# A change to a kernel

A Trainium2 kernel in raw Bass. Each change is traced through the code before it is run; then its result is given, and at the end why.

## The inputs

From the reference program:

~~~python
D_MODEL = 1024
BATCH = 1
SEQ = 256
DEPTH = 1
MIX_WIDTH = D_MODEL
POOL_WIDTH = MIX_WIDTH // 2
POOL_WINDOWS = (2, 4, 8, 16)
N_POOL_GROUPS = len(POOL_WINDOWS)
POOL_GROUP_WIDTH = POOL_WIDTH // N_POOL_GROUPS
ATTN_WIDTH = MIX_WIDTH - POOL_WIDTH
HEAD_DIM = 64
N_HEADS = ATTN_WIDTH // HEAD_DIM
IN_WIDTH = POOL_WIDTH + 3 * ATTN_WIDTH + N_HEADS
D_FF = 4 * D_MODEL
BLOCK_Q = 128
LN_EPS = 1e-5
NEG_INF = -1e30
ALPHA = float((2.0 * DEPTH) ** 0.25)
BETA = float((8.0 * DEPTH) ** -0.25)
DEPTH_2 = 2
N_MIXERS = 4
EPS = 1e-6
D_FF_2 = 2816
REL_BUCKETS = 32
REL_MAX_DIST = 2048
REL_HEADS = 8
A_HEADS = 8
A_HEAD_DIM = D_MODEL // A_HEADS
IDX_HEADS = 8
IDX_DIM = 64
TOPK_MAX = 256
Q_BLOCK = 128
A_SPLITS = (D_MODEL, 2 * D_MODEL, 3 * D_MODEL,
            3 * D_MODEL + IDX_HEADS * IDX_DIM,
            3 * D_MODEL + IDX_HEADS * IDX_DIM + IDX_DIM)
A_IN = 3 * D_MODEL + IDX_HEADS * IDX_DIM + IDX_DIM + IDX_HEADS
B_CHUNK = 128
B_HALF = 3 * D_MODEL
B_GROUPS = 8
def setup_inputs(seed=0):
    out = dict(first_inputs(seed))
    for name, value in second_inputs(seed + 1).items():
        if name != "x":
            out[name + "_2"] = value
    return out
def setup_inputs(seed=0):
    import zlib
    import numpy as np
    out = dict(_drawn_inputs(seed))
    spreads = {}
    factors = {'b_b_in_2': 3.995, 'b_ln_g_2': 3.398, 'b_ln_b_2': 8.0, 'b_b_sp_2': 3.303}
    for name, (base, spread) in spreads.items():
        noise = np.random.default_rng([zlib.crc32(name.encode()), seed]).standard_normal(out[name].shape)
        drawn = base * np.exp(spread * noise) if base else spread * noise
        out[name] = __import__('jax').numpy.asarray(drawn.astype(out[name].dtype))
    for name, factor in factors.items():
        out[name] = (out[name] * factor).astype(out[name].dtype)
    return out
~~~

## The kernel

This version passes the check below. Parts that the changes do not touch are left out, as marked.

~~~python
from collections import namedtuple
from contextlib import ExitStack
import numpy as np
import concourse.bass as bass
from concourse import mybir
F32 = mybir.dt.float32
F32R = mybir.dt.float32r
ACT = mybir.ActivationFunctionType
ALU = mybir.AluOpType
AX_X = mybir.AxisListType.X
P = 128
SEQ = 256
TT = SEQ // P
D = 1024
KD = D // P
N = 512
SLAB = 2048
RAW = 3
RING = 6
VW = 1024
VRING = 2
WIDTH = 512
HEADS = 8
DH1, DH2 = 64, 128
# ... lines 25 to 36 left out
FIRST_GATE = 12
def column_slabs(w, cols):
    part = w[:, cols].reshape(2, 4, P, N)
# ... lines 40 to 46 left out
def fused_slabs(up, down, width, chunks, cols):
    rows = row_slabs(down).reshape(chunks, width // 256, P, SLAB)
# ... lines 49 to 57 left out
    def upto(self, end):
        while self.next < min(end, self.total):
            self.one(self.next)
            self.next += 1
def spread(ap, dims):
    return bass.AP(tensor=ap.tensor, offset=ap.offset, ap=[ap.ap[0]] + dims)
Fused = namedtuple("Fused", "chunks tiles rows s lead start up down gated")
Unit = namedtuple("Unit", "kind m i last to factor wait")
def fused_shape(first, end, chunks, tiles):
    rows = tiles // 2
# ... lines 68 to 74 left out
def build(nc, dr):
    with ExitStack() as ctx:
        def sb(name, shape, dt=F32):
            return ctx.enter_context(nc.sbuf_tensor(name, shape, dt))
        def also(name, shape, words):
            return nc.alloc_sbuf_tensor_at(name, shape, F32, offset=nc.sbuf_base - 4 * words)
        def sem(name):
            return ctx.enter_context(nc.semaphore(name))
        def stage(name, signals, first=0, count=0):
            return namedtuple(name, "first end " + signals)(
                first, first + count, *[sem(f"{name}_{s}") for s in signals.split()])
# ... lines 86 to 88 left out
        vec = sb("vec", [P, VRING, VW])
        h = sb("h", [P, TT, D])
        xt = sb("xt", [P, 2, KD, SEQ], F32R)
# ... lines 92 to 94 left out
        htf = also("htf", [P, 2048], 2048)
        rb = sb("rb", [P, SEQ])
        bspb = sb("bspb", [P, 8, P])
        reg = sb("reg", [P, 7168])
        idr = sb("idr", [P, P], F32R)
        idf = sb("idf", [P, P])
        causal = sb("causal", [P, P])
        st = sb("st", [P, 264])
        acc = ctx.enter_context(nc.psum_tensor("acc", [P, 4, N], F32))
        mm = ctx.enter_context(nc.psum_tensor("mm", [P, 2, N], F32))
        tp = ctx.enter_context(nc.psum_tensor("tp", [P, 2, N], F32))
        SQ, RSTD, VAR, MV, BN, WI, PSC, BF, LRSTD = 0, 2, 4, 6, 10, 82, 106, 110, 166
        GAIN, BU = 192, 240
        CQ, MX, NEG, RS, REC, HALF, TOP = 112, 128, 132, 168, 148, 152, 156
        U1, V1, QT1, KT1, CF, NCF, GZ, GE = 0, 1024, 2048, 3072, 4096, 4352, 4608, 4864
# ... lines 110 to 114 left out
        vec_loaded = [sem(f"vec_loaded{i}") for i in range(VRING)]
        hi_done, lo_done, slab_used = sem("hi_done"), sem("lo_done"), sem("slab_used")
        const_loaded, half_set, idr_ready = sem("const_loaded"), sem("half_set"), sem("idr_ready")
# ... lines 118 to 128 left out
        PROJ = "unit_ready evac"
        ATT = ("sc_ready bias_ready p_ready tp_ready pt_ready pv_ready att_ready "
# ... lines 131 to 141 left out
            return Norm(order, 4 * i, TT * max(i - 1, 0), max(i - 1, 0), gain, split_to, *norm_sems)
        at = [0]
        def slabs(n):
# ... lines 145 to 152 stand in the diff
        mlp = stage("mlp", "unit_ready crossed evac hid_ready hi_ready ht_ready acc_ready", **slabs(4 * (DFF1 // 512)))
        l1 = stage("l1", LAYER)
        ffa = stage("ffa", FUSED, **slabs(3 * (DFF2 // 256)))
        a_in = stage("a_in", PROJ, **slabs(15))
        idx = stage("idx", "rel_ready relu_ready rel_used wi_copied wi_turned")
        att2 = stage("att2", ATT)
# ... lines 159 to 169 left out
        n0, n1, n2, n3, n4, n5, n6, n7 = (norm_stage(i, order, end) for i, (order, end) in enumerate((
# ... lines 171 to 187 left out
        IN_UNITS = unit_list(w_in, [("tokens", V1, N, None), ("wide", 0, 0, None), ("turned", QT1, N, DH1 ** -0.5),
# ... lines 189 to 195 left out
        GATE_UNIT = 2
        QI_UNIT = 4
        INDEX_AFTER = {4: 0, 5: 1, 8: 2, 9: 3}
        SELECT_AFTER = {6: (0, 0), 7: (0, 1), 9: (1, 0), 10: (1, 1)}
# ... lines 200 to 209 stand in the diff
            return ap.rearrange("p (i n) -> p i n", i=4)
        def place_of(g):
            return N * g if GROUPS[g][0] == 0 else 0
        def key_blocks(g):
            return sum(t + 1 for t, _ in GROUPS[:g])
        def xn_tile(t):
            return hid[:, :] if t == 0 else reg[:, 0:D]
        def acc_done(eng, src, ready, last):
            if last:
                eng.wait_ge(slab_used, src.end)
            else:
                eng.wait_ge(src.acc_ready, ready)
        def unit_done(eng, stg, f, c, i):
            if i == 0:
                eng.wait_ge(stg.unit_ready, c + 1)
# ... lines 225 to 272 left out
        def _(pq):
            def load_vec(v, free, count):
                if free is not None:
                    pq.wait_ge(free, count)
                src = dr["vectors"][v]
                pq.dma_start(vec[:, v % VRING, :],
                             bass.AP(tensor=src.tensor, offset=src.offset, ap=[[0, P], [1, VW]]))\
                  .then_inc(vec_loaded[v % VRING], 16)
            steps = [0]
            def power(n, value, eps, t, ready, base=0, to=LRSTD):
                pq.wait_ge(ready, base + t + 1)
                steps[0] += 1
                nc.gpsimd.tensor_scalar(st[:, VAR + t:VAR + t + 1], st[:, value:value + 1], eps, None,
                                        ALU.add).then_inc(pool_step, 1)
# ... lines 287 to 293 left out
            pq.dma_start(idf[:, :], dr["identity"]).then_inc(const_loaded, 16)
            pq.dma_start(causal[:, :], dr["causal"]).then_inc(const_loaded, 16)
            for place, name in ((reg[0:BUCKETS, BUCK:BUCK + DISTS], "buckets"),
# ... lines 297 to 299 left out
                                (st[0:HEADS, BF:BF + 1], "b_f"),
                                (st[:, GAIN:GAIN + 48], "gains"),
                                (st[:, BU:BU + 24], "bias_u")):
                pq.dma_start(place, dr[name]).then_inc(small_loaded, 16)
            nc.gpsimd.memset(st[:, HALF:HALF + 1], -0.5).then_inc(half_set, 1)
# ... lines 305 to 317 stand in the diff
            load_vec(2, n0.sum_ready, n0.groups + 4)
            load_vec(3, n0.sum_ready, n0.groups + 4)
            pq.wait_ge(table_stored, 16)
            table, tables = dr["table"], dr["tables"]
            pq.dma_start(tables, bass.AP(tensor=table.tensor, offset=table.offset,
                                         ap=[[0, P], [1, HEADS * DISTS]])).then_inc(tables_stored, 16)
# ... lines 324 to 350 left out
            rows = dr["vectors"][FIRST_GATE]
# ... lines 352 to 375 left out
        def _(act):
# ... lines 377 to 386 left out
            def xt_hi(n, g):
                j, t = n.order[g]
                act.wait_ge(n.tp_ready, n.groups + g + 1)
                to, src = xt[:, 0, 4 * j:4 * j + 4, t * P:(t + 1) * P], by_head(acc[:, 2 * t + j, :])
                if n.gain is None:
                    ins = nc.scalar.activation(to, src, ACT.Copy)
                else:
                    for k in range(4):
                        at = n.gain + 4 * j + k
                        ins = nc.scalar.activation(to[:, k, :], src[:, k, :], ACT.Copy, scale=st[:, at:at + 1])
                ins.then_inc(n.hi_ready, 1)
            def square(n, t):
# ... lines 399 to 401 left out
                nc.scalar.activation(reg[:, JUNK:JUNK + D], h[:, t, :], ACT.Square,
                                     scale=D ** -0.5, accum_out=st[:, SQ + t:SQ + t + 1])\
# ... lines 404 to 420 left out
            def fused(stg, f, n, gate):
                def crossed(c, i):
# ... lines 423 to 425 left out
                    pair = pair_of(stg, i)
                    nc.scalar.activation(halves_of(unit_buf(c, i)), pair[:, :, SEQ:N], ACT.Copy)\
                      .then_inc(stg.crossed, 1)
                def hidden_hi(c, i):
                    act.wait_ge(stg.hid_ready, 2 * c + i + 1)
                    if f.gated:
                        to, src = ht[:, c % 2, 0, i, :], unit_buf(c, i)[:, 0:SEQ]
                    else:
                        to = ht[:, c % 2, 0, 2 * i:2 * i + 2, :].rearrange("p q n -> p (q n)")
                        src = unit_buf(c, i)
                    nc.scalar.activation(to, src, ACT.Copy).then_inc(stg.hi_ready, 1)
# ... lines 437 to 461 left out
            def silu_gate(stg):
                def gate(c, i):
                    act.wait_ge(stg.scaled, 2 * c + i + 1)
# ... lines 465 to 467 left out
            def gelu_gate(c, i):
                for b in range(2):
                    act.wait_ge(mixb.scaled, 4 * c + 2 * i + b + 1)
# ... lines 471 to 483 stand in the diff
                            hid[:, place_of(g) + i * keys:place_of(g) + (i + 1) * keys],
                            s[:, i, :], ACT.Exp, bias=st[:, n:n + 1],
                            accum_out=st[:, r:r + 1])
                    ins.then_inc(a.p_ready, 1)
                def turned(g):
                    if g >= 2:
                        act.wait_ge(a.pv_ready, g)
                    for kb in range(GROUPS[g][0] + 1):
                        n = key_blocks(g) + kb
                        act.wait_ge(a.tp_ready, n + 1)
                        nc.scalar.activation(ptf[:, place_of(g) + kb * N:place_of(g) + (kb + 1) * N],
                                             tp[:, n % 2, :], ACT.Copy).then_inc(a.pt_ready, 1)
# ... lines 496 to 515 stand in the diff
                splits.upto(end + RING - 1)
                to_xt(1)
                splits.upto(end + RING)
            for i, ks in enumerate(PIECES[0:3]):
                act.dma_start(x_piece(ks), x_piece(ks, dr["x_turned"])).then_inc(piece_loaded[i], 16)
            for i, ks in enumerate(PIECES):
                act.wait_ge(piece_loaded[i], 32)
                nc.scalar.activation(x_part(0, ks), x_piece(ks), ACT.Copy).then_inc(x_hi, 1)
# ... lines 524 to 531 left out
            act.wait_ge(const_loaded, 32)
            nc.scalar.activation(idr[:, :], idf[:, :], ACT.Copy).then_inc(idr_ready, 1)
            for n, u in enumerate(IN_UNITS):
                if n == GATE_UNIT + 2:
                    z, e = reg[0:HEADS, GZ:GZ + SEQ], reg[0:HEADS, GE:GE + SEQ]
                    act.wait_ge(gates.z_ready, 1)
                    nc.scalar.activation(e, z, ACT.Abs).then_inc(gates.abs_ready, 1)
                    act.wait_ge(gates.abs_ready, 1)
# ... lines 540 to 554 stand in the diff
            norm(n1)
            fused(ffa, f_ffa, n1, silu_gate(ffa))
            norm(n2)
            def relus(g):
# ... lines 559 to 561 left out
                keys = 4 * P * (GROUPS[g][0] + 1)
                nc.scalar.activation(by_head(hlf[:, g % 2, 0:keys]), scores_of(g), ACT.Relu, scale=DI ** -0.5)\
                  .then_inc(idx.relu_ready, 1)
            for n, u in enumerate(A_UNITS[:-2]):
                splits.upto(u.m + (RING if n < LAST_A - 3 else 2))
                if n == 1:
# ... lines 568 to 574 stand in the diff
            fused(ffc, f_ffc, n4, silu_gate(ffc))
            norm(n5)
            for n, u in enumerate(B_UNITS):
                splits.upto(u.m + RING)
# ... lines 579 to 581 left out
                act.wait_ge(b_in.evac, n + 1)
# ... lines 583 to 587 left out
            act.wait_ge(n7.sq_ready, n7.tiles + 1)
            for j, to, done in ((0, VAR + 1, first_sum), (1, SQ + 1, n7.sq_ready)):
                act.wait_ge(n7.sum_ready, n7.groups + j + 3)
                nc.scalar.activation(reg[:, JUNK + j * N:JUNK + (j + 1) * N], h[:, 1, j * N:(j + 1) * N], ACT.Square,
                                     scale=D ** -0.5, accum_out=st[:, to:to + 1]).then_inc(done, 1)
            act.wait_ge(product_ready, 1)
            act.wait_ge(n7.rstd_ready, n7.tiles + 2)
            x = xn_tile(1)[:, N:D]
            nc.scalar.activation(x, x, ACT.Copy, scale=st[:, RSTD + 1:RSTD + 2]).then_inc(xn_ready_act, 1)
        @block.vector
        def _(dve):
            steps = [0]
            def step(ins):
                steps[0] += 1
                ins.then_inc(vector_step, 1)
                dve.wait_ge(vector_step, steps[0])
            def lo(m):
                dve.wait_ge(hi_done, m + 1)
                nc.vector.tensor_tensor(wlo[:, m % RING, :], raw[:, m % RAW, :], whi[:, m % RING, :],
                                        ALU.subtract).then_inc(lo_done, 1)
# ... lines 608 to 653 left out
            def xt_lo(n, g):
# ... lines 655 to 657 left out
                to, hi = xt[:, 1, place[0], place[1]], xt[:, 0, place[0], place[1]]
# ... lines 659 to 661 left out
                else:
                    for k in range(4):
                        at = n.gain + 4 * j + k
# ... lines 665 to 689 left out
            def fused(stg, f, n, unit):
                def taken(c, i):
                    dve.wait_ge(stg.crossed, 2 * c + i + 1)
                    pair = pair_of(stg, i)
# ... lines 694 to 696 left out
                def scaled(c, i):
                    for b in range(1 if f.gated else 2):
                        x = unit_buf(c, i)[:, b * SEQ:(b + 1) * SEQ]
                        nc.vector.tensor_tensor(x, x, rb[:, :], ALU.mult).then_inc(stg.scaled, 1)
                def hidden_lo(c, i):
                    dve.wait_ge(stg.hi_ready, 2 * c + i + 1)
                    if f.gated:
                        x = unit_buf(c, i)[:, 0:SEQ]
                        hi, to = ht[:, c % 2, 0, i, :], ht[:, c % 2, 1, i, :]
                    else:
                        x = unit_buf(c, i)
                        hi, to = (ht[:, c % 2, part, 2 * i:2 * i + 2, :].rearrange("p q n -> p (q n)")
# ... lines 709 to 758 left out
            def squared_unit(c, i):
                x = unit_buf(c, i)
                nc.vector.scalar_tensor_tensor(x, x, 0.0, x, ALU.max, ALU.mult).then_inc(mlp.hid_ready, 1)
            def mixed_unit(c, i):
# ... lines 763 to 772 left out
                nc.vector.tensor_tensor(x, mixed_of(c, i), x, ALU.mult).then_inc(mixb.hid_ready, 1)
            def normalize_v(c, t):
                part = slice(c % 2 * N, c % 2 * N + N)
# ... lines 776 to 785 left out
                step(nc.vector.scalar_tensor_tensor(x, x, st[:, MV + 2 * t:MV + 2 * t + 1], gain,
                                                    ALU.subtract, ALU.mult))
                nc.vector.scalar_tensor_tensor(x, x, st[:, LRSTD + t:LRSTD + t + 1], shift, ALU.mult, ALU.add)\
                  .then_inc(vln.done, 1)
            def attention(a, width, tiles, base, end, post, between, filler):
# ... lines 791 to 797 stand in the diff
                    mx, neg = st[:, MX:MX + 4], st[:, NEG + 4 * (g % 2):NEG + 4 * (g % 2) + 4]
                    step(nc.vector.tensor_reduce(mx, s, AX_X, ALU.max))
                    if a is att1:
                        cq = st[:, CQ + 8 * t + 4 * hh:CQ + 8 * t + 4 * hh + 4]
                        step(nc.vector.tensor_tensor(mx, mx, cq, ALU.add))
                        nc.vector.tensor_tensor(neg, cq, mx, ALU.subtract).then_inc(a.bias_ready, 1)
                    else:
                        nc.vector.tensor_scalar(neg, mx, -1.0, None, ALU.mult).then_inc(a.bias_ready, 1)
                def scaled(g):
                    dve.wait_ge(a.pv_ready, g + 1)
                    r = RS + 4 * g
                    step(nc.vector.reciprocal(st[:, REC:REC + 4], st[:, r:r + 4]))
                    if g == 2:
                        dve.wait_ge(a.xtp_ready, tiles // 4)
                    hh = GROUPS[g][1]
                    nc.vector.tensor_tensor(by_head(att[:, hh * 4 * width:(hh + 1) * 4 * width]),
                                            by_head(mm[:, g % 2, 0:4 * width]),
                                            spread(st[:, REC:REC + 4], [[1, 4], [0, width]]), ALU.mult)\
                      .then_inc(a.att_ready, 1)
                    dve.wait_ge(a.att_ready, g + 1)
                def turned(t):
                    for j in range(tiles // 4):
# ... lines 820 to 839 stand in the diff
                    return
                maxima(0)
                maxima(1)
                splits.upto(end + 1)
                between()
# ... lines 845 to 855 left out
            def evacuate(stg, n, u):
                dve.wait_ge(*u.wait)
                if u.kind == "wide" and stg is w_in:
                    nc.vector.tensor_scalar(reg[0:HEADS, GZ:GZ + SEQ], mm[0:HEADS, n % 2, 0:SEQ],
                                            st[0:HEADS, BF:BF + 1], None, ALU.add).then_inc(gates.z_ready, 1)
                    return
                if u.kind == "wide":
                    dve.wait_ge(n2.rb_ready, n2.rows + 1)
# ... lines 864 to 868 left out
                    ins.then_inc(stg.evac, 1)
                    return
                queries = stg is a_in and n in (QI_UNIT - 1, QI_UNIT)
                to = hid[:, u.i * N:(u.i + 1) * N] if queries else reg[:, u.to:u.to + N]
                if stg is a_in and u.kind == "tokens":
                    if n < 2:
                        dve.wait_ge(n2.rstd_ready, n2.tiles + u.i + 1)
# ... lines 876 to 884 left out
                ins.then_inc(stg.evac, 1)
# ... lines 886 to 892 left out
            for i, ks in enumerate(PIECES):
                dve.wait_ge(x_hi, i + 1)
                nc.vector.tensor_tensor(x_part(1, ks), x_piece(ks), x_part(0, ks), ALU.subtract).then_inc(x_lo, 1)
# ... lines 896 to 902 left out
            for b in range(2):
# ... lines 904 to 907 left out
                nc.vector.tensor_tensor(slab_half(wlo, 2, b), slab_half(raw, 2, b), slab_half(whi, 2, b),
                                        ALU.subtract).then_inc(lo_done if b == 1 else piece_lo, 1)
            splits.next = 3
            step(nc.vector.memset(reg[0:HEADS, ONES:ONES + SEQ], 1.0))
            for n, u in enumerate(IN_UNITS[:-2]):
                splits.upto(u.m + (3 if n < 2 else 4))
# ... lines 914 to 922 stand in the diff
                    step(nc.vector.scalar_tensor_tensor(z, z, 0.0, e, ALU.min, ALU.subtract))
                    step(nc.vector.tensor_tensor_scan(cf, reg[0:HEADS, ONES:ONES + SEQ], z, 0.0,
                                                      ALU.mult, ALU.add))
                    nc.vector.tensor_scalar(reg[0:HEADS, NCF:NCF + SEQ], cf, -1.0, None, ALU.mult)\
                      .then_inc(gates.cf_ready, 1)
# ... lines 928 to 967 stand in the diff
            for j in range(2):
                layer_sum(mlp, 0, j)
            layer_stats(l1, 0)
# ... lines 971 to 974 left out
            def index(g):
                t, hh = GROUPS[g]
                keys = P * (t + 1)
                score = reg[:, SCORE:SCORE + keys]
# ... lines 979 to 991 left out
            def select(t, part):
                keys = P * (t + 1)
                score, sel = reg[:, SCORE:SCORE + keys], reg[:, SEL + t * SEQ:SEL + t * SEQ + keys]
# ... lines 995 to 1017 left out
            def bias_and_select(g, s):
                t, hh = GROUPS[g]
                keys = P * (t + 1)
# ... lines 1021 to 1032 left out
            def stats(n):
                u = B_UNITS[n]
                dve.wait_ge(b_in.gelu_ready, n + 1)
                at = BN + 36 * u.i + 6 * (n // 2)
# ... lines 1037 to 1074 left out
        def _(pe):
# ... lines 1076 to 1089 left out
            def token_part(bank, m, t, ks, ready=None, release=False):
                for k in ks:
                    if k % 4 == 0:
                        pe.wait_ge(lo_done, m + k // 4 + 1)
                    ins = product(mm[:, bank, :], x_tile(k, t), col(m + k // 4, k % 4), k == 0, k == KD - 1)
                    if release and k % 4 == 3:
                        ins.then_inc(slab_used, 1)
                if ready is not None:
                    ins.then_inc(ready, 1)
            def token_unit(bank, m, t, last, ready):
                token_part(bank, m, t, range(KD), None if last else ready, last)
            def project(stg, n, u, middle=None):
                if n >= 2:
                    if stg is not w_in or n - 2 < GATE_UNIT:
                        pe.wait_ge(stg.evac, n - 1)
                    elif n - 2 == GATE_UNIT:
                        pe.wait_ge(gates.z_ready, 1)
                    else:
                        pe.wait_ge(stg.evac, n - 2)
                if u.kind == "tokens":
                    token_unit(n % 2, u.m, u.i, u.last, stg.unit_ready)
                elif u.kind == "turned":
                    for j in range(2):
                        if j == 1 and middle is not None:
                            middle()
                        for k in range(KD):
                            if k % 4 == 0:
                                pe.wait_ge(lo_done, u.m + k // 4 + 1)
                            ins = product(mm[:, n % 2, j * SEQ:(j + 1) * SEQ],
                                          col(u.m + k // 4, k % 4, (2 * u.i + j) * P, P), x_all(k),
                                          k == 0, k == KD - 1)
                            if u.last and j == 1 and k % 4 == 3:
                                ins.then_inc(slab_used, 1)
                    if not u.last:
                        ins.then_inc(stg.unit_ready, 1)
                else:
                    for k in range(KD):
                        if stg is w_in and k == 0:
                            pe.wait_ge(piece_lo, parts + 1)
                        elif k == (4 if stg is w_in else 0):
                            pe.wait_ge(lo_done, u.m + 1)
                        ins = product(mm[:, n % 2, 0:SEQ], wide(u.m, k, 0, P), x_all(k), k == 0, k == KD - 1)
                    ins.then_inc(slab_used, 1)
# ... lines 1133 to 1140 left out
            def out_slab(stg, t, j):
                n = stg.end - stg.first
                m = stg.first + j
                if t == 0:
                    pe.wait_ge(lo_done, m + 1)
                for k in range(2):
                    for half in range(2):
                        ins = product(acc[:, 2 * t + half, :], x_tile(2 * j + k, t), row(m, k, half),
                                      j == 0 and k == 0, j == n - 1 and k == 1)
                        if t == 0 and j == n - 1 and k == 1:
                            ins.then_inc(stg.acc_ready, 1)
                if t == 1:
                    ins.then_inc(slab_used, 1)
# ... lines 1154 to 1179 left out
            def fused(stg, f, norm, following=None):
# ... lines 1181 to 1322 left out
                if stg is mixb:
                    up(0, 0)
                    pe.wait_ge(b_in.evac, len(B_UNITS))
# ... lines 1326 to 1349 left out
                    tail_by_tile()
            def attention(a, score, value, width, out, between, filler, following, v_ready):
                tiles = HEADS * width // P
# ... lines 1353 to 1361 stand in the diff
                    pe.wait_ge(a.p_ready, g + 1)
                    for kb in range(t + 1):
# ... lines 1364 to 1370 stand in the diff
                            ins = nc.tensor.transpose(tp[:, n % 2, i * P:(i + 1) * P], hid[:, p:p + P],
                                                      idf[:, :])
                        ins.then_inc(a.tp_ready, 1)
                def values(g):
                    t, hh = GROUPS[g]
                    pe.wait_ge(a.pt_ready, key_blocks(g) + t + 1)
                    v_ready(g)
                    if g >= 2:
                        pe.wait_ge(a.att_ready, g - 1)
                    for i in range(4):
                        for kb in range(t + 1):
                            p = place_of(g) + kb * N + i * P
                            ins = nc.tensor.matmul(mm[:, g % 2, i * width:(i + 1) * width], ptf[:, p:p + P],
                                                   value(kb, 4 * hh + i), start=kb == 0, stop=kb == t)
# ... lines 1385 to 1390 stand in the diff
                            pe.wait_ge(a.xt_ready, g - 1)
                        for k in range(4):
                            ins = nc.tensor.transpose(tp[:, g % 2, k * P:(k + 1) * P],
                                                      att[:, (4 * j + k) * P:(4 * j + k + 1) * P], idf[:, :])
# ... lines 1395 to 1418 stand in the diff
                    pe.wait_ge(a.xt_ready, 2)
                    out_part(out, 1, 2, 0)
                    out_part(out, 1, 3, 0).then_inc(out.acc_ready, 1)
# ... lines 1422 to 1426 left out
                pe.wait_ge(a_in.evac, LAST_A - 1)
# ... lines 1428 to 1437 left out
                pe.wait_ge(a.xt_ready, tiles // 4)
# ... lines 1439 to 1446 left out
                pe.wait_ge(a.xt_ready, tiles // 4 + 1)
# ... lines 1448 to 1452 left out
                pe.wait_ge(a.xt_ready, tiles // 2)
# ... lines 1454 to 1461 left out
            for i, ks in enumerate(PIECES):
# ... lines 1463 to 1468 left out
                for t in range(TT):
                    for k in ks:
                        ins = product(mm[:, t, :], x_tile(k, t), col(k // 4, k % 4), k == 0, k == KD - 1)
                    if t == 0 and ks[-1] == KD - 1:
                        ins.then_inc(w_in.unit_ready, 1)
                if ks[-1] % 4 == 3:
                    ins.then_inc(slab_used, 1)
# ... lines 1476 to 1484 stand in the diff
            pe.wait_ge(gates.cf_ready, 1)
            pe.wait_ge(const_loaded, 32)
            for t in range(TT):
                ins = nc.tensor.transpose(tp[:, 0, 8 * t:8 * t + 8], reg[0:HEADS, CF + t * P:CF + (t + 1) * P],
# ... lines 1489 to 1508 stand in the diff
                def banded(out, t, kind, g, first, last):
                    b = (4 * kind + g) * P
                    return nc.tensor.matmul(out, reg[:, U1 + t * N + g * P:U1 + t * N + (g + 1) * P],
                                            band[:, b:b + P], start=first, stop=last)
                for p in range(2):
                    for q in range(2):
                        g, o = 2 * p + q, q * SEQ
                        banded(mm[:, p, o:o + P], 0, 0, g, True, True)
                        banded(mm[:, p, o + P:o + SEQ], 1, 1, g, True, False)
                        ins = banded(mm[:, p, o + P:o + SEQ], 0, 2, g, False, True)
                    ins.then_inc(pool.d_ready, 1)
                for p in range(2):
                    pe.wait_ge(pool.d_copied, p + 1)
                    for q in range(2):
                        g = 2 * p + q
                        ins = nc.tensor.matmul(mm[:, p, q * SEQ:(q + 1) * SEQ],
                                               reg[:, POOLW + g * P:POOLW + (g + 1) * P],
                                               htf[:, g * SEQ:(g + 1) * SEQ], start=True, stop=True)
# ... lines 1527 to 1533 stand in the diff
            def index_scores(g):
                t, hh = GROUPS[g]
                if g == 0:
                    pe.wait_ge(a_in.evac, QI_UNIT + 1)
                if g >= 2:
                    pe.wait_ge(idx.relu_ready, g - 1)
                keys = P * (t + 1)
                for i in range(4):
                    head = 4 * hh + i
# ... lines 1543 to 1561 left out
            pe.wait_ge(a_in.evac, LAST_A - 3)
# ... lines 1563 to 1569 left out
            def v_tile1(turn):
                pe.wait_ge(att2.att_ready, 1)
# ... lines 1572 to 1604 left out
def bands():
    s, to = np.arange(P)[:, None], np.arange(P)[None, :]
# ... lines 1607 to 1620 left out
def kernel(**inputs):
# ... lines 1622 to 1624 left out
    x, w_in, w_mix = a["x"][0], a["w_in"][0], a["a_w_in_2"][0]
# ... lines 1626 to 1655 left out
    rows = {"ln1_g": a["ln1_g"][0], "ln1_b": a["ln1_b"][0], "ln2_g": a["ln2_g"][0], "ln2_b": a["ln2_b"][0],
            "final": a["final_g_2"]}
    for j in range(3):
        part = slice(j * D, (j + 1) * D)
        rows[f"bias_v{j}"] = a["b_b_in_2"][0][HALF_B:][part]
        rows[f"gate_g{j}"], rows[f"gate_b{j}"] = a["b_ln_g_2"][0][part], a["b_ln_b_2"][0][part]
    s, to = np.arange(P)[None, :], np.arange(P)[:, None]
# ... lines 1663 to 1682 left out
    dr = {k: nc.dram_tensor(f"{k}_dram", v.shape, F32, kind="ExternalInput").ap() for k, v in arrays.items()}
    dr["table"] = nc.dram_tensor("table_dram", [HEADS, DISTS], F32, kind="Internal").ap()
    dr["tables"] = nc.dram_tensor("tables_dram", [P, HEADS * DISTS], F32, kind="Internal").ap()
    dr["out"] = nc.dram_tensor("out_dram", [SEQ, D], F32, kind="ExternalOutput").ap()
# ... lines 1687 to 1689 left out
~~~

## The check

Each version is built for the chip and then run in the instruction-level simulator with its race detector on. The run must end, and the outputs must be finite and agree with the reference within bounds. A version can fail by a data race, a semaphore race, a deadlock, NaN or inf, wrong values, a read of memory that it has not written, or a refusal by the build. The simulator fills memory that was never written with NaN and refuses most reads of bytes that still belong to an earlier tile. The race detector takes semaphore waits and drains, with what follows from them, as order. Queue order serves between TensorE's matmuls and transposes, except in the row-tile case below; on another engine it does not order a compute instruction's write after an earlier compute instruction's read, whatever the distance. It also counts as data races, when nothing orders them, two engines on one PSUM bank and 32-partition quadrant, reads included; two matmuls from different row tiles of one tiling mode into one bank and quadrant; and two Pool instructions in which different Q7 cores both read or both write the same 16 partitions, the cores being counted from each operand's start partition. A wait on an engine's compute instruction covers its earlier compute instructions. Most reads of SBUF or PSUM bytes last written under another tensor's name are refused, padding included.

## Change 1, to the kernel above

~~~diff
--- before.py
+++ after.py
@@ -145,8 +145,8 @@
             at[0] += n
             return dict(first=at[0] - n, count=n)
         w_in = stage("w_in", PROJ, **slabs(9))
-        gates = stage("gates", "z_ready abs_ready exp_ready ln_ready cf_ready nc_hi nc_ready cq_ready")
-        pool = stage("pool", "d_ready d_copied y_ready y_scaled hi_ready xt_ready")
+        gates = stage("gates", "z_ready abs_ready exp_ready ln_ready cf_ready nc_hi nc_ready cq_ready rows_ready rows_copied")
+        pool = stage("pool", "d_ready d_copied y_ready hi_ready xt_ready")
         att1 = stage("att1", ATT)
         w_out = stage("w_out", "acc_ready", **slabs(4))
         l0 = stage("l0", LAYER)
@@ -200,10 +200,11 @@
         GROUPS = [(t, hh) for t in range(TT) for hh in range(2)]
         ptf, att = hlf[:, 0, :], hlf[:, 1, :]
         nc_hi, nc_lo = ht[0:HEADS, 0, 1, 2, :], ht[0:HEADS, 0, 1, 3, :]
-        def scores_of(g, a=None):
-            at = 2 * (min(g, 1) if a is att1 else g % 2)
-            pair = acc[:, at:at + 2, :].rearrange("p b (i n) -> p (b i) n", i=2)
+        def scores_of(g):
+            pair = acc[:, 2 * (g % 2):2 * (g % 2) + 2, :].rearrange("p b (i n) -> p (b i) n", i=2)
             return pair[:, :, 0:P * (GROUPS[g][0] + 1)]
+        forget = acc[:, :, :].rearrange("p b (i n) -> p (b i) n", i=2)
+        forget_tile1 = vec[:, :, :].rearrange("p r (i n) -> p (r i) n", n=SEQ)
         def half_of(head):
             return 64 * (head % 4 // 2), (2 * (head // 4) + head % 2) * SEQ
         def by_head(ap):
@@ -305,13 +306,13 @@
             pq.wait_ge(gates.z_ready, 1)
             pq.dma_start(h[:, :, :].rearrange("p t d -> p (t d)")[:, 0:12 * P], dr["bands"])\
               .then_inc(bands_loaded, 16)
-            for v in range(VRING):
-                load_vec(v, None, 0)
             pq.wait_ge(table_copied, 1)
             pq.dma_start(dr["table"], reg[0:HEADS, TABLE:TABLE + DISTS]).then_inc(table_stored, 16)
             pq.wait_ge(pool.d_ready, 2)
             for t in range(TT):
                 pq.dma_start(h[:, t, :], dr["x"][t * P:(t + 1) * P, :]).then_inc(h_loaded, 16)
+            for v in range(VRING):
+                load_vec(v, att1.bias_ready, 4)
             pq.wait_ge(half_set, 1)
             for t in range(TT):
                 power(l0, MV + 2 * t + 1, LN_EPS, t, l0.var_ready)
@@ -471,13 +472,13 @@
                     x, at = unit_buf(c, i)[:, b * SEQ:(b + 1) * SEQ], BU + 4 * c + 2 * i + b
                     ins = nc.scalar.activation(x, x, ACT.Gelu_apprx_tanh, bias=st[:, at:at + 1])
                 ins.then_inc(mixb.gate_ready, 1)
-            def attention(a, tiles, base, end, between):
+            def attention(a, tiles, base, end, between=None):
                 def exps(g):
                     act.wait_ge(a.bias_ready, g + 1)
                     if g >= 2:
                         act.wait_ge(a.tp_ready, key_blocks(g))
                     keys = P * (GROUPS[g][0] + 1)
-                    s = scores_of(g, a)
+                    s = scores_of(g)
                     for i in range(4):
                         n, r = NEG + 4 * (g % 2) + i, RS + 4 * g + i
                         ins = nc.scalar.activation(
@@ -496,20 +497,29 @@
                 def to_xt(t):
                     for j in range(tiles // 4):
                         tp_to_xt(a.xtp_ready, tiles // 4 * t + j, base + 4 * j, t, a.hi_ready)
-                if a is att2:
-                    splits.upto(end + 1)
+                if a is att1:
+                    exps(0)
+                    exps(1)
+                    turned(0)
+                    turned(1)
+                    splits.upto(end + RING - 1)
+                    exps(2)
+                    between()
+                    exps(3)
+                    turned(2)
+                    splits.upto(end + RING)
+                    to_xt(0)
+                    turned(3)
+                    to_xt(1)
+                    return
+                splits.upto(end + 1)
                 exps(0)
                 exps(1)
-                splits.upto(end + 1)
-                between()
                 turned(0)
                 turned(1)
                 splits.upto(end + 4)
-                if a is att2:
-                    to_xt(0)
+                to_xt(0)
                 exps(2)
-                if a is att1:
-                    to_xt(0)
                 turned(2)
                 exps(3)
                 turned(3)
@@ -540,15 +550,19 @@
                     nc.scalar.activation(e, e, ACT.Exp, scale=-1.0).then_inc(gates.exp_ready, 1)
                     act.wait_ge(gates.exp_ready, 1)
                     nc.scalar.activation(e, e, ACT.Ln, bias=1.0).then_inc(gates.ln_ready, 1)
-                if n == GATE_UNIT + 4:
+                if n == GATE_UNIT + 3:
                     act.wait_ge(gates.cf_ready, 1)
                     nc.scalar.activation(nc_hi, reg[0:HEADS, NCF:NCF + SEQ], ACT.Copy).then_inc(gates.nc_hi, 1)
+                if n == GATE_UNIT + 4:
+                    act.wait_ge(gates.rows_ready, 1)
+                    nc.scalar.activation(forget_tile1[:, :, 0:P], forget[:, :, 0:P], ACT.Copy)\
+                      .then_inc(gates.rows_copied, 1)
                 splits.upto(u.m + RING)
             def pooled():
-                splits.upto(w_in.end + RING)
-                act.wait_ge(pool.y_scaled, 4)
-                nc.scalar.activation(xt[:, 0, 0:4, :].rearrange("p k n -> p (k n)"), htf[:, 1024:2048],
-                                     ACT.Copy).then_inc(pool.hi_ready, 1)
+                for g in range(4):
+                    act.wait_ge(pool.y_ready, g // 2 + 1)
+                    nc.scalar.activation(xt[:, 0, g, :], mm[:, g // 2, g % 2 * SEQ:(g % 2 + 1) * SEQ], ACT.Copy,
+                                         scale=st[:, PSC + g:PSC + g + 1]).then_inc(pool.hi_ready, 1)
             attention(att1, WIDTH // P, WIDTH // P, w_in.end, pooled)
             norm(n0, squares=False)
             fused(mlp, f_mlp, None, lambda c, i: None)
@@ -568,7 +582,7 @@
                     rb_copy(n2)
                 if n in INDEX_AFTER:
                     relus(INDEX_AFTER[n])
-            attention(att2, D // P, 0, a_in.end, lambda: None)
+            attention(att2, D // P, 0, a_in.end)
             norm(n3)
             fused(ffb, f_ffb, n3, silu_gate(ffb))
             norm(n4)
@@ -791,7 +805,7 @@
                 def maxima(g):
                     t, hh = GROUPS[g]
                     dve.wait_ge(a.sc_ready, g + 1)
-                    s = scores_of(g, a)
+                    s = scores_of(g)
                     post(g, s)
                     if g >= 2:
                         dve.wait_ge(a.p_ready, g - 1)
@@ -820,20 +834,19 @@
                         tp_to_xt(a.hi_ready, tiles // 4 * t + j, base + 4 * j, t, a.xt_ready)
                 if a is att1:
                     maxima(0)
+                    maxima(1)
+                    evacuate(w_in, len(IN_UNITS) - 2, IN_UNITS[-2])
                     splits.upto(end + 2)
-                    evacuate(w_in, len(IN_UNITS) - 2, IN_UNITS[-2])
-                    maxima(1)
+                    maxima(2)
+                    between()
+                    maxima(3)
                     splits.upto(end + 3)
-                    between()
-                    splits.upto(end + 4)
-                    maxima(2)
                     scaled(0)
                     scaled(1)
-                    splits.upto(end + 5)
+                    splits.upto(end + 4)
                     turned(0)
-                    maxima(3)
+                    scaled(2)
                     splits.upto(end + RING)
-                    scaled(2)
                     scaled(3)
                     filler()
                     turned(1)
@@ -914,9 +927,9 @@
                 if n == GATE_UNIT:
                     dve.wait_ge(small_loaded, 7 * 16)
                 evacuate(w_in, n, u)
-                if n > 0:
+                if n > 0 and n != GATE_UNIT + 2:
                     splits.upto(u.m + RING - 1)
-                if n == GATE_UNIT + 3:
+                if n == GATE_UNIT + 2:
                     z, e = reg[0:HEADS, GZ:GZ + SEQ], reg[0:HEADS, GE:GE + SEQ]
                     cf = reg[0:HEADS, CF:CF + SEQ]
                     dve.wait_ge(gates.ln_ready, 1)
@@ -928,40 +941,40 @@
                     dve.wait_ge(gates.nc_hi, 1)
                     nc.vector.tensor_tensor(nc_lo, reg[0:HEADS, NCF:NCF + SEQ], nc_hi, ALU.subtract)\
                       .then_inc(gates.nc_ready, 1)
+                    splits.upto(u.m + RING - 1)
+                if n == GATE_UNIT + 3:
+                    dve.wait_ge(const_loaded, 32)
+                    dve.wait_ge(gates.rows_copied, 1)
+                    for to, at in ((bspb[:, :, :], 0), (forget_tile1[:, :, P:SEQ], P)):
+                        nc.vector.tensor_tensor(to, forget[:, :, at:at + P], spread(causal[:, :], [[0, HEADS], [1, P]]),
+                                                ALU.add).then_inc(gates.rows_copied, 1)
                 if n == len(IN_UNITS) - 3:
                     dve.wait_ge(table_ready, 1)
                     nc.vector.tensor_copy(reg[0:HEADS, TABLE:TABLE + DISTS], tp[0:HEADS, 1, 0:DISTS])\
                       .then_inc(table_copied, 1)
                     dve.wait_ge(gates.cq_ready, 1)
                     step(nc.vector.tensor_copy(st[:, CQ:CQ + 16], tp[:, 0, 0:16]))
-            dve.wait_ge(const_loaded, 32)
-            def mask_diagonal(g, s):
-                keys = P * (GROUPS[g][0] + 1)
-                d = s[:, :, keys - P:keys]
-                step(nc.vector.tensor_tensor(d, d, spread(causal[:, :], [[0, 4], [1, P]]), ALU.add))
+            dve.wait_ge(gates.rows_copied, 3)
+            def forget_and_mask(g, s):
+                t, hh = GROUPS[g]
+                rows = (bspb, forget_tile1)[t]
+                step(nc.vector.tensor_tensor(s, s, rows[:, 4 * hh:4 * hh + 4, :], ALU.add))
             def pooled():
                 evacuate(w_in, len(IN_UNITS) - 1, IN_UNITS[-1])
                 for p in range(2):
                     dve.wait_ge(pool.d_ready, p + 1)
                     nc.vector.tensor_copy(htf[:, p * N:(p + 1) * N], mm[:, p, :]).then_inc(pool.d_copied, 1)
-                for p in range(2):
-                    dve.wait_ge(pool.y_ready, p + 1)
-                    for q in range(2):
-                        g = 2 * p + q
-                        nc.vector.tensor_scalar(htf[:, D + g * SEQ:D + (g + 1) * SEQ],
-                                                mm[:, p, q * SEQ:(q + 1) * SEQ],
-                                                st[:, PSC + g:PSC + g + 1], None, ALU.mult)\
-                          .then_inc(pool.y_scaled, 1)
-                dve.wait_ge(pool.hi_ready, 1)
-                nc.vector.tensor_tensor(xt[:, 1, 0:4, :].rearrange("p k n -> p (k n)"), htf[:, D:2 * D],
-                                        xt[:, 0, 0:4, :].rearrange("p k n -> p (k n)"), ALU.subtract)\
-                  .then_inc(pool.xt_ready, 1)
+                for g in range(4):
+                    dve.wait_ge(pool.hi_ready, 2 * (g // 2) + 2)
+                    nc.vector.scalar_tensor_tensor(xt[:, 1, g, :], mm[:, g // 2, g % 2 * SEQ:(g % 2 + 1) * SEQ],
+                                                   st[:, PSC + g:PSC + g + 1], xt[:, 0, g, :],
+                                                   ALU.mult, ALU.subtract).then_inc(pool.xt_ready, 1)
             def first_sums():
                 dve.wait_ge(h_loaded, 16 * TT)
                 for j in range(2):
                     layer_sum(w_out, 0, j)
                 layer_stats(l0, 0)
-            attention(att1, DH1, WIDTH // P, WIDTH // P, w_in.end, mask_diagonal, pooled, first_sums)
+            attention(att1, DH1, WIDTH // P, WIDTH // P, w_in.end, forget_and_mask, pooled, first_sums)
             layer_rest(l0, n0, 0, 0)
             layer_tile1(l0, n0, w_out, 0)
             fused(mlp, f_mlp, None, squared_unit)
@@ -1353,9 +1366,9 @@
                 def scores(g):
                     t, hh = GROUPS[g]
                     if g >= 2:
-                        pe.wait_ge(a.p_ready, g if a is att1 else g - 1)
+                        pe.wait_ge(a.p_ready, g - 1)
                     for i in range(4):
-                        ins = score(scores_of(g, a)[:, i, :], t, 4 * hh + i, P * (t + 1))
+                        ins = score(scores_of(g)[:, i, :], t, 4 * hh + i, P * (t + 1))
                     ins.then_inc(a.sc_ready, 1)
                 def turn_probs(g):
                     t, hh = GROUPS[g]
@@ -1364,7 +1377,7 @@
                         n = key_blocks(g) + kb
                         if n >= 2:
                             pe.wait_ge(a.pt_ready, n - 1)
-                        if g == 2 and kb < tiles // 4:
+                        if g == (3 if a is att1 else 2) and kb < tiles // 4:
                             pe.wait_ge(a.xt_ready, kb + 1)
                         for i in range(4):
                             p = place_of(g) + (i * (t + 1) + kb) * P
@@ -1385,6 +1398,8 @@
                     ins.then_inc(a.pv_ready, 1)
                 def turn_att(t):
                     pe.wait_ge(a.att_ready, 2 * t + 2)
+                    if a is att1 and t == 0:
+                        pe.wait_ge(a.pt_ready, 3)
                     for j in range(tiles // 4):
                         g = tiles // 4 * t + j
                         if g >= 2:
@@ -1395,24 +1410,27 @@
                         ins.then_inc(a.xtp_ready, 1)
                 scores(0)
                 if a is att1:
-                    filler()
                     scores(1)
-                    between(lambda: (turn_probs(0), turn_probs(1)))
+                    pool_unit(0, 1)
+                    pool_unit(1, 0)
+                    turn_probs(0)
+                    turn_probs(1)
                     scores(2)
-                    pe.wait_ge(pool.xt_ready, 1)
+                    pool_unit(1, 1)
+                    scores(3)
+                    between()
+                    turn_probs(2)
+                    pe.wait_ge(pool.xt_ready, 4)
                     out_slab(out, 0, 0)
                     values(0)
                     values(1)
                     out_slab(out, 0, 1)
                     turn_att(0)
-                    scores(3)
-                    turn_probs(2)
-                    pe.wait_ge(a.xt_ready, 1)
-                    out_slab(out, 0, 2)
                     values(2)
                     turn_probs(3)
+                    out_slab(out, 0, 2)
+                    values(3)
                     out_slab(out, 0, 3)
-                    values(3)
                     out_slab(out, 1, 0)
                     turn_att(1)
                     out_slab(out, 1, 1)
@@ -1476,9 +1494,21 @@
             for n, u in enumerate(IN_UNITS[:-2]):
                 if n >= 2:
                     project(w_in, n, u)
-            pe.wait_ge(w_in.evac, len(IN_UNITS) - 4)
-            pool_bank, pool_unit = (len(IN_UNITS) - 2) % 2, IN_UNITS[-2]
-            token_part(pool_bank, pool_unit.m, 0, range(4))
+                if n == GATE_UNIT + 3:
+                    pe.wait_ge(gates.nc_ready, 1)
+                    pe.wait_ge(idr_ready, 1)
+                    for head in range(HEADS):
+                        pick = spread(idr[0:HEADS, head:head + 1], [[0, P]])
+                        nc.tensor.matmul(forget[:, head, :], pick, nc_hi, start=True, stop=False)
+                        ins = nc.tensor.matmul(forget[:, head, :], pick, nc_lo, start=False, stop=True)
+                    ins.then_inc(gates.rows_ready, 1)
+            def pool_unit(t, part):
+                n = len(IN_UNITS) - 2 + t
+                if part == 0:
+                    pe.wait_ge(w_in.evac, n - 2)
+                token_part(n % 2, IN_UNITS[n].m, t, range(4 * part, 4 * part + 4),
+                           w_in.unit_ready if (t, part) == (0, 1) else None, t == 1)
+            pool_unit(0, 0)
             pe.wait_ge(small_loaded, 7 * 16)
             nc.tensor.matmul(tp[0:HEADS, 1, 0:DISTS], reg[0:BUCKETS, REL:REL + HEADS],
                              reg[0:BUCKETS, BUCK:BUCK + DISTS], start=True, stop=True).then_inc(table_ready, 1)
@@ -1489,20 +1519,12 @@
                                           idf[0:HEADS, 0:HEADS])
             ins.then_inc(gates.cq_ready, 1)
             pe.wait_ge(w_in.evac, len(IN_UNITS) - 3)
-            pe.wait_ge(gates.nc_ready, 1)
-            pe.wait_ge(idr_ready, 1)
+            pe.wait_ge(gates.rows_copied, 3)
             def score1(out, t, head, keys):
                 r, c = half_of(head)
-                nc.tensor.matmul(out, reg[r:r + 64, QT1 + c + t * P:QT1 + c + (t + 1) * P],
-                                 reg[r:r + 64, KT1 + c:KT1 + c + keys], start=True, stop=False)
-                pick = spread(idr[0:HEADS, head:head + 1], [[0, P]])
-                nc.tensor.matmul(out, pick, nc_hi[:, 0:keys], start=False, stop=False)
-                return nc.tensor.matmul(out, pick, nc_lo[:, 0:keys], start=False, stop=True)
-            def pool_rest():
-                token_part(pool_bank, pool_unit.m, 0, range(4, KD), w_in.unit_ready)
-            def pooled(turn):
-                project(w_in, len(IN_UNITS) - 1, IN_UNITS[-1])
-                turn()
+                return nc.tensor.matmul(out, reg[r:r + 64, QT1 + c + t * P:QT1 + c + (t + 1) * P],
+                                        reg[r:r + 64, KT1 + c:KT1 + c + keys], start=True, stop=True)
+            def pooled():
                 pe.wait_ge(bands_loaded, 16)
                 pe.wait_ge(w_in.evac, len(IN_UNITS) - 1)
                 band = h[:, :, :].rearrange("p t d -> p (t d)")
@@ -1527,7 +1549,7 @@
                     ins.then_inc(pool.y_ready, 1)
             attention(att1, score1, lambda kb, head: reg[:, V1 + kb * N + head * DH1:
                                                          V1 + kb * N + (head + 1) * DH1],
-                      DH1, w_out, pooled, pool_rest, n0, lambda g: None)
+                      DH1, w_out, pooled, None, n0, lambda g: None)
             pe.wait_ge(idr_ready, 1)
             fused(mlp, f_mlp, n0, n1)
             fused(ffa, f_ffa, n1, n2)
~~~

### Trace

1. Hunks in order.
 - Semaphores: `rows_ready` and `rows_copied` are added; `y_scaled` goes.
 - `scores_of` always uses acc banks 2(g%2), 2(g%2)+1. New views are `forget` (all acc, 8 x 256) and `forget_tile1` (all `vec`, 8 x 256).
 - Pool queue: the first two `load_vec` calls move after the h loads and wait on `att1.bias_ready` 4.
 - ACT: new att1 order, `nc_hi` one unit earlier, a copy out of `forget`, and `pooled` writing xt hi from mm.
 - DVE: new att1 order, gate scan one unit earlier, two mask adds into `bspb` and `vec`, `forget_and_mask`, and xt lo straight from mm.
 - PE: forget matmuls after unit 5, `pool_unit`, single-matmul scores, new order, changed waits.

2. Unit numbers. Nine slabs give V as n=0,1 (m=0), gate n=2 (m=2), Q n=3,4 (m=3), K n=5,6 (m=5), U n=7,8 (m=7). w_in.end is 9. The gate unit does not increment `evac`, so all of w_in gives 8.

3. Does the earlier gate chain close on itself? DVE n=4 evacuates unit 4, then waits for `ln_ready`. ACT gives that at its n=4, after hi up to slab 8. Slab 8 needs raw slot 2 back from slab 5, and DVE has made lo up to 7 at n=3 (`upto(3+5)`). DVE gives `cf_ready`, ACT n=5 gives `nc_hi`, and DVE gives `nc_ready`. PE reaches its wait after project(5), which needs evac 3, already reached by unit 3. The chain runs forward.

4. ACT n=5 then does hi 9 and 10, whose ring slots belong to slabs 3 and 4, used at PE n=4; raw slots need lo 6 and 7, done. DVE n=5 does lo up to 9 before `wait_ge(gates.rows_copied, 1)`. ACT n=6 waits `rows_ready` 1, which follows `nc_ready`. No circle here.

5. PSUM for `forget`. Each head takes 256 of a bank's 512 columns: hi with start, lo with stop, before the next head starts. The Trainium skill's PSUM page says a start clears written-bits of the whole bank, not data; head 0 has finished when head 1 clears, so its sum stands. All eight pick from rows 0..7, one row tile.

6. Readers of `forget`. ACT copies columns 0..127 and increments to 1; DVE waits for 1, so ACT and DVE never share a bank at once. DVE's two adds bring 3, and PE waits `rows_copied` 3 before scores(0). Can different increments meet the wait for 1? DVE's own come after that wait, so only ACT's can. Order is fixed.

7. Values. Tile 0 needs keys 0..127 plus causal: `bspb`. Tile 1 needs keys 0..127 unmasked (ACT copy) and 128..255 plus causal. `forget_and_mask` adds 4 heads by 128 or 256, matching s. The scores lose exactly the terms that this addition restores.

8. Storage owners. DVE's last read of `forget_tile1` is the step inside maxima(3), before the fourth `bias_ready`; the vec DMA waits for 4. ACT's write precedes through rows_copied. For `bspb`, the DMA filling it for mixb lies in omitted lines; the seven small loads counted by `7 * 16` leave no place for it among them. No printed line shows an early load.

9. Acc reuse. scores(2) waits `p_ready` 1 and overwrites banks 0,1 after exps(0); scores(3) waits 2 for banks 2,3. out_slab(0,0) writes banks 0,1 after turn_probs(2), which waits `p_ready` 3. out_slab(1,0) writes 2,3 after turn_probs(3), which waits 4. Heads 0,1 of a group use rows at 0 in one bank, heads 2,3 rows at 64 in the other, so row tiles never meet in one bank.

10. mm reuse. pool_unit(0,0) takes bank 1 after evac 5 (unit 5); pool_unit(1,0) takes bank 0 after evac 6 (unit 6). Bands wait evac 8. For the y products, bank p waits `d_copied` p+1. ACT reads bank g//2 after `y_ready`; DVE waits `hi_ready` 2, 2, 4, 4, so ACT has left each bank first. PE then waits `xt_ready` 4 before values(0) overwrites bank 0.

11. The xt write: are the x tiles still being read? y_ready follows pool_unit(1,1) on PE, the last reader. Is PSC visible to ACT? DVE waits `small_loaded` 112, then z_ready, which ACT waited on. The DVE instruction has one PSUM tensor, a pointer scalar and an SBUF tensor, within the skill's limit of one PSUM tensor input.

12. tp banks. turn_probs(0) and (1) overwrite CQ and table only after p_ready, itself after DVE's step on CQ. turn_probs(2) uses n=2,3, waiting pt_ready 1 and 2. turn_att(0) takes bank 0 and waits pt_ready 3, that is turned(2)'s first block. turn_probs(3) block 0 takes bank 0 and waits xt_ready 1, so the DVE read is over; block 1 waits pt_ready 4. turn_att(1) takes bank 1 after values(3) waited pt_ready 6. The removed wait before out_slab(0,2) is replaced by that xt_ready 1.

13. Cross-engine order in att1. ACT `pooled` needs PE `pooled`, which needs DVE's evacuation of unit 8 after maxima(2); scores(2) precedes. DVE `pooled` needs hi_ready 4, which ACT gives after exps(2). exps(3) needs bias 4 (maxima(3)) and tp_ready 4 (turn_probs(2), before the xt wait). turned(2) needs pv 2; turn_att(0) needs att_ready 2 from scaled(0), scaled(1). turned(3) needs pv 3 from values(2), ahead of it on PE. All advance.

14. Slabs in att1. ACT hi 13 needs slab 7 used (pool_unit(1,0)) and lo 10 (DVE `upto(11)` before maxima(2)). hi 14 needs slab 8 used and lo 11 (`upto(12)`). DVE `upto(13)` supplies lo 12 for out_slab(0,3) before turned(0); lo 14 waits hi 14, made by ACT before to_xt(0). No shortage.

15. MX is rewritten in maxima(1) right after `neg` reads it. Is a write after a read unordered on DVE? The step in forget_and_mask completes between them, and its wait covers the earlier subtract. Hid and ptf: exps(2) waits tp_ready 2, exps(3) waits 4, turned(2) waits pv 2, turned(3) waits pv 3; att's second tile waits xtp_ready 1.

16. Weighing: no fault was followed to an end. The riskiest new access is `vec` as a holder of tile 1's rows, closed by `load_vec(v, att1.bias_ready, 4)`; beside it stands `bspb`, whose DMA lines are omitted. The forecast is a pass.

Verdict before the run: it passes the check (chance of passing: 83 in 100).

### Result

The version passed the check.

## Why change 1 passed

A near version failed with a data race:

~~~text
PsumBankConflict: PSUM bank conflict (core 0): Activation READ(acc) and the earlier DVE READ(acc) both use PSUM bank 0, partitions 0-31, and nothing orders them: the earlier instruction is DVE instruction #32 and engine Activation is only synchronized with DVE instructions through #27.
Prior Instruction I-2552 : DVE TensorTensor out=[dt.float32@vec_set+128:[[2048, 128], [256, 8], [1, 128]]] in=[dt.float32@acc_set+128:[[2048, 128], [256, 8], [1, 128]], dt.float32@causal_set:[[128, 128], [0, 8], [1, 128]]] op=AluOpType.add  update:S[gates_rows_copied]++1
[cut]
~~~

From that version to this one:

~~~diff
--- before.py
+++ after.py
@@ -945,5 +945,5 @@
                 if n == GATE_UNIT + 3:
                     dve.wait_ge(const_loaded, 32)
-                    dve.wait_ge(gates.rows_ready, 1)
+                    dve.wait_ge(gates.rows_copied, 1)
                     for to, at in ((bspb[:, :, :], 0), (forget_tile1[:, :, P:SEQ], P)):
                         nc.vector.tensor_tensor(to, forget[:, :, at:at + P], spread(causal[:, :], [[0, HEADS], [1, P]]),
@@ -966,5 +966,5 @@
                     nc.vector.tensor_copy(htf[:, p * N:(p + 1) * N], mm[:, p, :]).then_inc(pool.d_copied, 1)
                 for g in range(4):
-                    dve.wait_ge(pool.hi_ready, g + 1)
+                    dve.wait_ge(pool.hi_ready, 2 * (g // 2) + 2)
                     nc.vector.scalar_tensor_tensor(xt[:, 1, g, :], mm[:, g // 2, g % 2 * SEQ:(g % 2 + 1) * SEQ],
                                                    st[:, PSC + g:PSC + g + 1], xt[:, 0, g, :],
~~~

The easiest place to break is the PSUM reading of `forget`, which spans all four `acc` banks. ACT copies `forget[:, :, 0:P]` after `act.wait_ge(gates.rows_ready, 1)`. DVE reads the same banks twice for its two mask adds. Both are reads, but of one bank and quadrant by two engines, which the check counts as a race. `dve.wait_ge(gates.rows_copied, 1)` holds DVE back until ACT's copy is finished; DVE's own two increments come later, so only ACT can supply the first. PE then waits for 3 before scores overwrite `acc`.

The near version waited on `rows_ready` there, so both engines started from the same event. Its message names DVE's add from `acc_set+128`, the second trip of that loop, against an "Activation READ(acc)" on bank 0; the ACT instruction is not printed, and is likely the copy into `forget_tile1`.

The other differing line guards `mm` the same way: bank `g // 2` holds two groups, so `hi_ready` must reach 2 or 4 before DVE reads. With `g + 1`, DVE at g=0 could read bank 0 while ACT copies group 1; that alone was not run.

The rule comes from the check and the message. The Trainium skill's PSUM page agrees: ScalarE read against VectorE read raised `PSUM_COLLISION`. The near version was not run on a chip.

The trace in hindsight. The forecast was right. Step 6 decided it: it closed ACT against DVE on `forget` with the wait for 1, the line that the near version lacked. Step 10 closed the same hazard in `mm` with the waits 2, 2, 4, 4, the other line that differs. Step 16 ranked the reuse of `vec` and `bspb` above these bank reads; the near run shows that the `acc` reads were a place that really broke. Step 8 rested on left-out lines for the DMA that fills `bspb`; the pass settles that doubt for the simulator only.

To carry over. When a change lets ScalarE and VectorE both read a PSUM bank, check that one engine waits for the other's last read of that bank, and not merely for the matmul that filled it. Where a bank holds several groups, count the wait by bank rather than by group.
